# A change to a kernel

A Trainium2 kernel in Tile for eight cores. Each change is traced through the code before it is run; then its result is given, and at the end why.

## The inputs

From the reference program:

~~~python
D_MODEL = 1024
BATCH = 1
SEQ = 2048
DEPTH = 1
N_HEADS = 16
N_KV_HEADS = 4
HEAD_DIM = 64
ATTN_WIDTH = N_HEADS * HEAD_DIM
KV_WIDTH = N_KV_HEADS * HEAD_DIM
WINDOW = 128
BLOCK = 128
REL_BUCKETS = 32
REL_MAX_DIST = 128
NEG_INF = -1e30
HYENA_WIDTH = 1024
HYENA_ORDER = 2
SHORT_CONV = 3
FILTER_EMB = 33
FILTER_HIDDEN = 64
DECAY_FAST = 0.3
DECAY_SLOW = 1.5
DECAY_TARGET = 1e-2
N_BRANCHES = 2
SPLIT_SIZES = (ATTN_WIDTH, KV_WIDTH, KV_WIDTH, ATTN_WIDTH,
               (HYENA_ORDER + 1) * HYENA_WIDTH, HYENA_WIDTH, N_BRANCHES * D_MODEL)
IN_COLS = ATTN_WIDTH + 2 * KV_WIDTH + ATTN_WIDTH + (HYENA_ORDER + 1) * HYENA_WIDTH + HYENA_WIDTH + N_BRANCHES * D_MODEL
DEEPNORM_ALPHA = (2 * DEPTH) ** 0.25
DEEPNORM_BETA = (8 * DEPTH) ** -0.25
LN_EPS = 1e-5
kernel_name = "hybrid_swa_hyena_deepnorm_encoder"
_drawn_inputs = setup_float32
def setup_float32(seed: int = 0) -> dict:
    key = jax.random.key(0)
    ks = jax.random.split(key, 24)
    f32 = jnp.float32
    nrm = lambda k, shape, sc: jax.random.normal(k, shape, f32) * sc
    L_ = DEPTH
    C3 = (HYENA_ORDER + 1) * HYENA_WIDTH
    return {
        "x": nrm(ks[0], (BATCH, SEQ, D_MODEL), 1.0),
        "w_in": nrm(ks[1], (L_, D_MODEL, IN_COLS), D_MODEL ** -0.5),
        "rel_bias": nrm(ks[2], (REL_BUCKETS, N_HEADS), 0.5),
        "attn_sink": nrm(ks[3], (L_, N_HEADS), 0.5),
        "conv_w": nrm(ks[4], (L_, SHORT_CONV, C3), SHORT_CONV ** -0.5),
        "conv_b": nrm(ks[5], (L_, C3), 0.01),
        "filt_w1": nrm(ks[6], (L_, FILTER_EMB, FILTER_HIDDEN), FILTER_EMB ** -0.5),
        "filt_b1": nrm(ks[7], (L_, FILTER_HIDDEN), 0.1),
        "filt_w2": nrm(ks[8], (L_, FILTER_HIDDEN, FILTER_HIDDEN), FILTER_HIDDEN ** -0.5),
        "filt_b2": nrm(ks[9], (L_, FILTER_HIDDEN), 0.1),
        "filt_w3": nrm(ks[10], (L_, FILTER_HIDDEN, FILTER_HIDDEN), FILTER_HIDDEN ** -0.5),
        "filt_b3": nrm(ks[11], (L_, FILTER_HIDDEN), 0.1),
        "filt_w4": nrm(ks[12], (L_, FILTER_HIDDEN, 2 * HYENA_WIDTH), 0.05 * FILTER_HIDDEN ** -0.5),
        "filt_freq": 1.0 + nrm(ks[13], (L_, FILTER_HIDDEN), 0.05),
        "hyena_skip": nrm(ks[14], (L_, HYENA_WIDTH), 1.0),
        "w_branch_attn": nrm(ks[15], (L_, ATTN_WIDTH, D_MODEL), DEEPNORM_BETA * ATTN_WIDTH ** -0.5),
        "w_branch_hyena": nrm(ks[16], (L_, HYENA_WIDTH, D_MODEL), DEEPNORM_BETA * HYENA_WIDTH ** -0.5),
        "w_out": nrm(ks[17], (L_, D_MODEL, D_MODEL), DEEPNORM_BETA * D_MODEL ** -0.5),
        "ln_g": 1.0 + nrm(ks[18], (L_, D_MODEL), 0.01),
        "ln_b": nrm(ks[19], (L_, D_MODEL), 0.01),
    }
def setup_float32(seed=0):
    import zlib
    import numpy as np
    out = dict(_drawn_inputs(seed))
    spreads = {}
    factors = {'rel_bias': 8.0,
     'attn_sink': 8.0,
     'conv_b': 31.504,
     'filt_b1': 8.0,
     'filt_b2': 7.515,
     'filt_b3': 7.564,
     'filt_freq': 8.0,
     'w_branch_attn': 4.906,
     'ln_g': 33.704,
     'ln_b': 32.981}
    for name, (base, spread) in spreads.items():
        noise = np.random.default_rng([zlib.crc32(name.encode()), seed]).standard_normal(out[name].shape)
        drawn = base * np.exp(spread * noise) if base else spread * noise
        out[name] = __import__('jax').numpy.asarray(drawn.astype(out[name].dtype))
    for name, factor in factors.items():
        out[name] = (out[name] * factor).astype(out[name].dtype)
    return out
def setup_inputs():
    return {k: jnp.asarray(v).astype(jnp.bfloat16) for k, v in setup_float32(0).items()}
~~~

## The kernel

This version passes the check below. Parts that the changes do not touch are left out, as marked.

~~~python
import math
import ml_dtypes
import numpy as np
import concourse.bass as bass
from concourse import mybir
from concourse.replica_groups import PhysicalAddress, get_dma_mask_from_physical, logical_to_physical_core_id
BF = mybir.dt.bfloat16
F32 = mybir.dt.float32
AF = mybir.ActivationFunctionType
ALU = mybir.AluOpType
AX = mybir.AxisListType
bf16 = ml_dtypes.bfloat16
RG = [list(range(8))]
SEQ = 2048
ALPHA = 2.0 ** 0.25
NEG = -1e30
ROUND = 1.5 * 2.0 ** 23
def input_shard_spec():
    return {"x": (None, ("core_a", "core_b", "hbm"), None)}
def _t5_bucket(rel):
    half, max_exact = 16, 8
    ret = (rel > 0).astype(np.int32) * half
    n = np.abs(rel)
    n_safe = np.maximum(n, 1).astype(np.float32)
    large = max_exact + (np.log(n_safe / max_exact) / math.log(128 / max_exact) * (half - max_exact)).astype(np.int32)
    large = np.minimum(large, half - 1)
    return (ret + np.where(n < max_exact, n, large)).astype(np.int32)
def _constants():
# ... lines 29 to 50 left out
    c1col = np.stack([c1.reshape(4, 128).T, -c1.reshape(4, 128).T], 1).reshape(128, 8) / 2048.0
    rows = c1[None]
# ... lines 53 to 73 left out
    sel[np.arange(128) % 64, np.arange(128)] = 1.0
    ids = np.concatenate([eye, eye, -eye, eye[::-1], sel], 1)
    rel = np.arange(512) - 255
    oh = np.zeros((33, 512))
# ... lines 78 to 81 left out
    c = lambda a, dt=bf16: np.ascontiguousarray(a.astype(dt))
    return dict(ft=c(ft), it=c(it), c1col=c(c1col), rows=c(rows), feat=c(feat, f32), dec=c(d), ids=c(ids), oh=c(oh))
def kernel(tc, ins, outs):
    nc = tc.nc
    out = outs[0]
    cn = {k: nc.inline_tensor(v, name="hk_" + k) for k, v in _constants().items()}
    bvec = nc.dram_tensor("hk_bvec", [2, 512], BF)
    x = ins["x"][0]
    w_in = ins["w_in"][0].rearrange("(k p) c -> p k c", p=128)
    gpid = nc.gpsimd.partition_id()
    ds = bass.ds
    sdma, gdma, adma = nc.sync.dma_start, nc.gpsimd.dma_start, nc.scalar.dma_start
    with tc.sbuf_pool(name="big", bufs=1) as big, tc.sbuf_pool(name="cst", bufs=1) as cst, \
            tc.sbuf_pool(name="t4", bufs=8) as t4p, tc.sbuf_pool(name="wk", bufs=2) as wk, \
            tc.psum_pool(name="pmm", bufs=2) as pmm, tc.psum_pool(name="ptr", bufs=1) as ptr, \
            tc.psum_pool(name="psc", bufs=2) as psc, tc.psum_pool(name="pft", bufs=2) as pft, \
            tc.psum_pool(name="ppv", bufs=1) as ppv:
        def t4(name, shape=(128, SEQ), dt=BF):
            return t4p.tile(list(shape), dt, name=name, tag="t4")
        KB = 1024
        oA, oB, oC, oD, oE, oG, oM = 0, 32 * KB, 56 * KB, 80 * KB, 94 * KB, 110 * KB, 118 * KB
        epos = [oC]
        def early(name, shape, dt):
            nb = int(np.prod(shape[1:])) * (4 if dt == F32 else 2)
            t = big.tile(list(shape), dt, name=name, offset=epos[0])
            epos[0] += (nb + 31) // 32 * 32
            assert epos[0] <= oD
            return t
        xT = big.tile([128, 8, 4, 8, 64], BF, name="xT", offset=oA)
        ft = big.tile([128, 12288], BF, name="ftab", offset=oB)
        fte = ft[:, 0:4096].rearrange("p (b j s f) -> p b j s f", b=2, j=2, s=2)
        fto = ft[:, 4096:].rearrange("p (j s i a f) -> p j s i a f", j=4, s=2, i=4, a=2)
        wA = big.tile([128, 7, 8, 128], BF, name="wA", offset=oD)
        gates = big.tile([128, 16, 256], BF, name="gates", offset=oG)
        mg = big.tile([128, 8, 256], BF, name="mg", offset=oM)
        xmine = cst.tile([128, 4, 8, 64], BF, name="xmine")
        xs = [big.tile([128, 1024], BF, name=f"xs{j}", offset=oE + 8 * KB + 2 * KB * j) for j in range(2)]
        GB = {0: 4608, 1: 3584, 2: 2560, 3: 5632, 4: 0, 6: 1536}
        def load_w(g):
            if g == 5:
                half = (pid // 2) * 64
                sdma(out=wA[:, 5, :, 0:64], in_=w_in[:, :, ds(1024 + half, 64)])
                sdma(out=wA[:, 5, :, 64:128], in_=w_in[:, :, ds(1280 + half, 64)])
            else:
                sdma(out=wA[:, g, :, :], in_=w_in[:, :, ds(GB[g] + pid * 128, 128)])
        wb = {}
        def load_wb(d2):
            wb[d2] = big.tile([128, 8, 256], BF, name=f"wb{d2}", offset=oE + 4 * KB * (d2 % 4))
            c = 6656 + 256 * d2
            sdma(out=wb[d2][:], in_=w_in[:, :, c:c + 256])
        ids = cst.tile([128, 640], BF, name="ids")
        ident = ids[:, 0:128]
        adma(out=ident, in_=cn["ids"][:, 0:128])
        for j in range(2):
            sdma(out=xs[j][:], in_=x[128 * j:128 * j + 128, :])
        pid = nc.sync.partition_id()
        warm = cst.tile([1, 8], F32, name="warm")
        nc.vector.memset(warm[:], 0.0)
        nc.scalar.activation(warm[:], warm[:], AF.Silu)
        load_w(0)
        load_w(1)
        mrow = early("mrow", [32, 128], BF)
        nc.vector.memset(mrow[:], 0.0)
        prow = early("prow", [32, 128], BF)
        nc.vector.memset(prow[:], 0.0)
        cw = ins["conv_w"][0].rearrange("j (g c) -> j g c", g=3)
        cb = ins["conv_b"].rearrange("a (g c) -> a g c", g=3)
        w1b = early("w1b", [33, 64], BF)
        adma(out=w1b[:], in_=ins["filt_w1"][0])
        for i, nm in enumerate(["filt_b1", "filt_b2", "filt_b3", "filt_freq"]):
            n = 2 if i >= 2 else 1
            adma(out=mrow[i:i + 1, 0:64 * n].rearrange("a (n c) -> a n c", n=n),
                 in_=ins[nm][:, :].unsqueeze(1).to_broadcast([1, n, 64]))
        feat = early("feat", [33, 256], F32)
        gdma(out=feat[:], in_=cn["feat"][ds(gpid, 1)].rearrange("a p f -> (a p) f"))
        w2b = early("w2b", [64, 64], BF)
        adma(out=w2b[:], in_=ins["filt_w2"][0])
        w3b = early("w3b", [64, 2, 64], BF)
        adma(out=w3b[:], in_=ins["filt_w3"][0].unsqueeze(1).to_broadcast([64, 2, 64]))
        for j in range(3):
            gdma(out=prow[3 * j:3 * j + 3, :], in_=cw[j, :, ds(gpid * 128, 128)])
        gdma(out=prow[9:12, :], in_=cb[0, :, ds(gpid * 128, 128)])
        rb = early("rb", [33, 2], BF)
        nc.vector.memset(rb[:], 1.0)
        gdma(out=rb[0:32, :], in_=ins["rel_bias"][:, ds(gpid * 2, 2)])
        oh = early("oh", [33, 512], BF)
        gdma(out=oh[:], in_=cn["oh"][:])
        def mm_psum(name):
            return pmm.tile([128, 512], F32, name=name, tag="mm")
        def ft_psum(name):
            return pft.tile([128, 512], F32, name=name, tag="ft")
        def gate_unit(d2):
            ps = mm_psum("gps")
            for a in range(2):
                for k in range(8):
                    nc.tensor.matmul(ps[:, 256 * a:256 * a + 256], wb[d2][:, k, 128 * a:128 * a + 128],
                                     xmine[:, :, k, :], start=(k == 0), stop=(k == 7))
            nc.scalar.activation(gates[:, 2 * d2:2 * d2 + 2, :].rearrange("p a b -> p (a b)"), ps[:], AF.Tanh, scale=0.5)
        with tc.manual_schedule(engines={mybir.EngineType.PE}):
            for j in range(2):
                tp = (ptr, psc)[j].tile([128, 8, 128], BF, name="xtp", tag=("tr", "sc")[j])
                for k in range(8):
                    nc.tensor.transpose(tp[:, k, :], xs[j][:, 128 * k:128 * k + 128], ident)
                for h in range(2):
                    (nc.vector.tensor_copy if h == 0 else nc.scalar.copy)(xmine[:, 2 * j + h], tp[:, :, 64 * h:64 * h + 64])
            nc.vector.tensor_copy(wA[:, 4, 0, 0:1], xmine[:, 3, 0, 0:1])
            with tc.collective(replica_groups=RG, shared_outs=[xT[:]], sems=4) as cc:
                incs = []
                for i in range(4):
                    incs.append(cc.remote_dma_broadcast_einops(xT[:, :, i], xmine[:, i], remote_sem=cc.sems[i],
                                                               repeat="R p k f -> S p R k f"))
                for i in range(4):
                    cc.wait_inc(cc.sems[i], incs[i], acquire=[xT[:, :, i]])
            for g in (4, 5):
                load_w(g)
            sink = cst.tile([128, 2], BF, name="sink")
            sdma(out=ids[:, 128:640], in_=cn["ids"][:, 128:640])
            sdma(out=sink[:], in_=ins["attn_sink"][0:1, ds(pid * 2, 2)].to_broadcast([128, 2]))
            w4 = early("w4", [128, 256], BF)
            w4d = ins["filt_w4"][0]
            sdma(out=w4[0:64, 0:128], in_=w4d[:, ds(pid * 128, 128)])
            sdma(out=w4[64:128, 0:128], in_=w4d[:, ds(1024 + pid * 128, 128)])
            skip = cst.tile([1, 128], BF, name="skip")
            sdma(out=skip[:], in_=ins["hyena_skip"][:, ds(pid * 128, 128)])
            load_w(6)
            rows = cst.tile([1, 512], BF, name="rows")
            sdma(out=rows[:], in_=cn["rows"][:])
            c1col = cst.tile([128, 8], BF, name="c1col")
            sdma(out=c1col[:], in_=cn["c1col"][:])
            dec = cst.tile([128, 16, 128], BF, name="dec", tag="dec")
            sdma(out=dec[:], in_=cn["dec"][ds(pid, 1)].rearrange("a p j c -> (a p) j c"))
            load_w(2)
            load_w(3)
            for q in range(6):
                sdma(out=ft[:, 2048 * q:2048 * q + 2048], in_=cn["ft"][:, 2048 * q:2048 * q + 2048])
            for d2 in range(4):
                load_wb(d2)
            def proj(g, q):
                ps = mm_psum("pj")
                for k in range(8):
                    nc.tensor.matmul(ps[:], wA[:, g, k, :], xT[:, 2 * q:2 * q + 2, :, k, :],
                                     start=(k == 0), stop=(k == 7))
                return ps
            par = cst.tile([128, 32], F32, name="par")
            mpar = cst.tile([128, 32], F32, name="mpar")
            def small_params(row, dst):
                pp = ptr.tile([128, 8, 128], BF, name="pp", tag="tr")
                nc.tensor.transpose(pp[:, 0, 0:32], row[:, :], ids[0:32, 0:32])
                nc.vector.tensor_copy(dst[:], pp[:, 0, 0:32])
            conv_in = {}
            def conv_u(g):
                u = early("u", [128, SEQ + 2], BF) if g < 2 else t4("u", (128, SEQ + 2))
                nc.gpsimd.memset(u[:, 0:1], 0.0)
                nc.gpsimd.memset(u[:, SEQ + 1:SEQ + 2], 0.0)
                conv_in[g] = u
                return u
            def conv_chunk(g, q):
                u = conv_in[g] if g in conv_in else conv_u(g)
                ps = proj(g, q)
                nc.scalar.copy(u[:, 1 + 512 * q:513 + 512 * q], ps[:])
            def conv_finish(g, gi):
                u = conv_in[g]
                c0 = t4("c0")
                for hh in range(2):
                    cs = slice(1024 * hh, 1024 * hh + 1024)
                    nc.scalar.activation(c0[:, cs], u[:, 1 + 1024 * hh:1025 + 1024 * hh], AF.Identity,
                                         scale=par[:, 3 + gi:4 + gi], bias=par[:, 9 + gi:10 + gi])
                    for tap, o in ((0, 0), (2, 2)):
                        tmp = wk.tile([128, 1024], BF, name="ctmp", tag="th")
# ... lines 251 to 253 left out
                return c0
            qT = t4("qT")
            kT = t4("kT")
            kv = t4("kv")
            vt = cst.tile([128, 16, 64], BF, name="vt")
            def q_chunk(q):
                ps = proj(4, q)
                nc.scalar.mul(qT[:, 512 * q:512 * q + 512], ps[:], 0.125)
            def kv_chunk(q):
                cs = slice(512 * q, 512 * q + 512)
                ps = proj(5, q)
                nc.vector.tensor_copy(kv[:, cs], ps[:])
            def kv_chunk2(q):
                cs = slice(512 * q, 512 * q + 512)
                ps = psc.tile([128, 512], F32, name="kdup", tag="sc")
                nc.tensor.matmul(ps[:], ids[:, 512:640], kv[:, cs], start=True, stop=True)
                nc.scalar.copy(kT[:, cs], ps[:])
                tp = ptr.tile([128, 8, 128], BF, name="vtp", tag="tr")
                for j in range(4):
                    b = 4 * q + j
                    nc.tensor.transpose(tp[:, j, 0:64], kv[64:128, 128 * b:128 * b + 128], ids[64:128, 64:128])
                nc.vector.tensor_copy(vt[:, 4 * q:4 * q + 4, :], tp[:, 0:4, 0:64])
            def silu(g, dst, q):
                ps = proj(g, q)
                nc.scalar.activation(dst[:, 512 * q:512 * q + 512], ps[:], AF.Silu)
            frs = cst.tile([128, 1], F32, name="frs")
            w1 = early("w1", [33, 64], F32)
            w2 = early("w2", [64, 64], F32)
            w3 = early("w3", [64, 128], F32)
            hmine = early("hmine", [128, 256], BF)
            tt_ = early("mlp_t", [128, 256], F32)
            kk_ = early("mlp_k", [128, 256], F32)
            hh_ = early("mlp_h", [64, 256], F32)
            def mlp_prep():
                small_params(mrow, mpar)
                nc.vector.tensor_scalar(frs[:], mpar[:, 3:4], 1.0 / (2 * math.pi), None, op0=ALU.mult)
                nc.vector.tensor_copy(w1[:], w1b[:])
                nc.vector.tensor_copy(w2[:], w2b[:])
                nc.vector.tensor_copy(w3[:], w3b[:].rearrange("p a b -> p (a b)"))
            def mlp_layer(l):
                w, np_ = [(w1, 64), (w2, 64), (w3, 128)][l]
                ps = ppv.tile([128, 512], F32, name="mlp", tag="pv")
                nc.tensor.matmul(ps[0:np_, 0:256], w[:], (feat if l == 0 else hh_)[:], start=True, stop=True)
                nc.vector.tensor_scalar(tt_[0:np_], ps[0:np_, 0:256], mpar[0:np_, l:l + 1], frs[0:np_],
                                        op0=ALU.add, op1=ALU.mult)
                nc.vector.tensor_scalar(kk_[0:np_], tt_[0:np_], ROUND, None, op0=ALU.add)
                nc.vector.tensor_scalar(kk_[0:np_], kk_[0:np_], ROUND, None, op0=ALU.subtract)
                nc.vector.tensor_sub(tt_[0:np_], tt_[0:np_], kk_[0:np_])
                nc.scalar.activation(hh_[:] if l < 2 else hmine[:], tt_[0:np_], AF.Sin, scale=6.2831845)
            uv = [conv_u(g)[:, 1:SEQ + 1].rearrange("p (r i f) -> p r i f", r=8, i=4) for g in range(2)]
            def conv_piece(g, i):
                ps = mm_psum("pj")
                for k in range(8):
                    nc.tensor.matmul(ps[:], wA[:, g, k, :], xT[:, :, i, k, :], start=(k == 0), stop=(k == 7))
                (nc.scalar.copy if g == 0 else nc.vector.tensor_copy)(uv[g][:, :, i, :],
                                                                      ps[:].rearrange("p (r f) -> p r f", r=8))
            mlp_prep()
            mlp_layer(0)
            conv_piece(0, 0)
            mlp_layer(1)
            conv_piece(1, 0)
            mlp_layer(2)
            conv_piece(0, 1)
            conv_piece(1, 1)
            small_params(prow, par)
            for i in (2, 3):
                conv_piece(0, i)
                conv_piece(1, i)
            h3 = early("h3", [128, 8, 256], BF)
            with tc.collective(replica_groups=RG, shared_outs=[h3[:]], sems=1) as cc:
                (r0,) = cc.sems
                inc = cc.remote_dma_broadcast_einops(h3[:], hmine[:], remote_sem=r0, repeat="R p f -> S p R f")
                cc.wait_inc(r0, inc, acquire=[h3[:]])
            ps = ppv.tile([128, 512], F32, name="bvp", tag="pv")
            nc.tensor.matmul(ps[0:2, :], rb[:], oh[:], start=True, stop=True)
            bv = early("bv", [2, 512], BF)
            nc.vector.tensor_copy(bv[:], ps[0:2, :])
            gdma(out=bvec[:, :], in_=bv[:])
            biasr = early("biasr", [128, 2, 384], BF)
            for h in range(2):
                gdma(out=biasr[:, h, :], in_=bass.AP(bvec, 512 * h, [[1, 128], [1, 384]]))
# ... lines 335 to 342 left out
            bias = cst.tile([128, 2, 384], BF, name="bias")
            for h in range(2):
                ps = ft_psum("bflip")
                nc.tensor.matmul(ps[:, 0:384], ids[:, 384:512], biasr[:, h, :], start=True, stop=True)
                nc.vector.tensor_copy(bias[:, h, :], ps[:, 0:384])
            nsink = cst.tile([128, 2], F32, name="nsink")
            nc.vector.tensor_scalar(nsink[:], sink[:], -1.0, None, op0=ALU.mult)
            kv_chunk2(3)
            z = hvc
# ... lines 352 to 354 left out
            dt = cst.tile([128, 8, 4, 128], BF, name="dt", tag="dtpm")
            w4v = w4[:].rearrange("p (s c) -> p s c", s=2)
            h3f = h3[:].rearrange("p a b -> p (a b)")
            def samples(pr, half, jj):
                ps = ft_psum("hg")
                psv = ps[:].rearrange("p (a s c) -> p a s c", a=2, s=2)
                for a in range(2):
                    m = (pr * 2 + half) * 4 + jj + a
                    rhs = w4v if half == 0 else w4v[:, ::-1, :]
                    nc.tensor.matmul(psv[:, a], h3f[:, 128 * m:128 * m + 128], rhs, start=True, stop=True)
                m0 = (pr * 2 + half) * 4 + jj
                dv = dec[:, m0:m0 + 2, :].unsqueeze(2).to_broadcast([128, 2, 2, 128])
                o = dt[:, pr * 4 + jj:pr * 4 + jj + 2]
                o = o[:, :, 0:4:3, :] if half == 0 else o[:, :, 1:3, :]
                nc.vector.tensor_tensor(o, psv, dv, op=ALU.mult)
            def sample_fix():
                ps = ft_psum("hx")
                nc.tensor.matmul(ps[0:1, 0:256], h3f[:, 0:1], w4[:], start=True, stop=True)
                hrow = early("hrow", [1, 256], F32)
                nc.vector.tensor_copy(hrow[:], ps[0:1, 0:256])
                nc.vector.tensor_add(hrow[:, 0:128], hrow[:, 0:128], hrow[:, 128:256])
                nc.vector.scalar_tensor_tensor(dt[0:1, 0, 0], skip[:], 2.0, hrow[:, 0:128], op0=ALU.mult, op1=ALU.add)
                nc.vector.tensor_copy(dt[0:1, 0, 3], dt[0:1, 0, 1])
                nc.vector.memset(dt[0:1, 0, 1], 0.0)
            kf = cst.tile([128, 4, 2, 512], BF, name="kf")
            eo, bfn = [], [0]
            def butterfly(pe, po, dst):
                if not eo:
                    eot = cst.tile([128, 4, 512], BF, name="eo", tag="dec")
# ... lines 384 to 388 left out
                ev = wk.tile([128, 512], BF, name="ev", bufs=1)
# ... lines 390 to 394 left out
            def k_even(i):
                fs = slice(128 * i, 128 * i + 128)
                pe = ft_psum("kpe")
                for b in range(2):
                    o = pe[:, 256 * b:256 * b + 256]
                    for j in range(2):
                        dd = dt[:, 2 * b + j]
                        for s in range(2):
                            nc.tensor.matmul(o, fte[:, b, j, s, fs], dd[:, 2 * s:2 * s + 2].rearrange("p s c -> p (s c)"),
                                             start=(j == 0 and s == 0), stop=(j == 1 and s == 1))
                kst[i] = pe
            def k_odd(i):
                po = ft_psum("kpo")
                for a in range(2):
                    o = po[:, 256 * a:256 * a + 256]
                    for j in range(4):
                        dd = dt[:, 4 + j]
                        for s in range(2):
                            nc.tensor.matmul(o, fto[:, j, s, i, a], dd[:, 2 * s:2 * s + 2].rearrange("p s c -> p (s c)"),
                                             start=(j == 0 and s == 0), stop=(j == 3 and s == 1))
                butterfly(kst[i], po, kf[:, i])
# ... lines 416 to 419 left out
            def a_qk(n):
                kb0, kb1 = max(0, n - 1), min(16, n + 2)
                nb = kb1 - kb0
                nk = 128 * nb
                b0 = 128 * (kb0 - n + 1)
                pool, tag = ((psc, "sc"), (pft, "ft"))[n % 2]
                sc = [pool.tile([128, 512], F32, name="sc", tag=tag) for h in range(2)]
                for h in range(2):
                    nc.tensor.matmul(sc[h][:, 0:nk], qT[64 * h:64 * h + 64, 128 * n:128 * n + 128],
                                     kT[64 * h:64 * h + 64, 128 * kb0:128 * kb1], start=True, stop=True)
                Ps, Ss = [], []
                for h in range(2):
                    S = wk.tile([128, 385], F32, name="S", bufs=2)
                    nm = wk.tile([128, 1], F32, name="nm", bufs=3)
                    nc.gpsimd.tensor_copy(S[:, nk:nk + 1], nsink[:, h:h + 1])
                    nc.vector.tensor_tensor_reduce(S[:, 0:nk], sc[h][:, 0:nk], bias[:, h, b0:b0 + nk], -1.0,
                                                   nsink[:, h:h + 1], op0=ALU.add, op1=ALU.min, accum_out=nm[:])
                    Ss.append((S, nm))
                for h in range(2):
                    S, nm = Ss[h]
                    P = wk.tile([128, 385], BF, name="P", bufs=4)
                    sm = wk.tile([128, 1], F32, name="sm")
                    nc.scalar.activation(P[:, 0:nk + 1], S[:, 0:nk + 1], AF.Exp, bias=nm[:], scale=-1.0, accum_out=sm[:])
                    rs = wk.tile([128, 1], F32, name="rs")
                    nc.vector.reciprocal(rs[:], sm[:])
                    nc.vector.tensor_scalar(P[:, 0:nk], P[:, 0:nk], rs[:], None, op0=ALU.mult)
                    Ps.append(P)
                blk[n] = (kb0, nb, Ps)
            def a_tr(n):
                kb0, nb, Ps = blk[n]
                tp = ptr.tile([128, 8, 128], BF, name="ptp", tag="tr")
                PT = wk.tile([128, 6, 128], BF, name="PT")
                for h in range(2):
                    for b in range(nb):
                        nc.tensor.transpose(tp[:, h * nb + b, :], Ps[h][:, 128 * b:128 * b + 128], ident)
                nc.scalar.copy(PT[:, 0:2 * nb, :], tp[:, 0:2 * nb, :])
                blk[n] = (kb0, nb, PT)
            pvt = {}
            def a_pv(n):
                kb0, nb, PT = blk[n]
                n4, nn = n // 4, n % 4
                if nn == 0:
                    pvt[n4] = ppv.tile([128, 512], F32, name="pv", tag="pv")
                pv = pvt[n4]
                for b in range(nb):
                    for h in range(2):
                        nc.tensor.matmul(pv[64 * h:64 * h + 64, 128 * nn:128 * nn + 128], vt[:, kb0 + b, :],
                                         PT[:, h * nb + b, :], start=(b == 0), stop=(b == nb - 1),
                                         skip_group_check=True)
                if nn == 3:
                    nc.vector.tensor_tensor(yA[:, 512 * n4:512 * n4 + 512], pv[:], ag[:, 512 * n4:512 * n4 + 512],
                                            op=ALU.mult)
            nc.scalar.copy(w4[:, 128:256], w4[:, 0:128])
            nc.vector.tensor_scalar(w4[64:128, 128:256], w4[64:128, 128:256], -1.0, None, op0=ALU.mult)
            zt = t4("zt", (128, 8, 2, 128))
            def z_fold(pr, jj):
                ps = ft_psum("zf")
                for a in range(2):
                    m = jj + a
                    t0, st = (512 * (m % 2) + 2 * (m // 2), 4) if pr == 0 else (256 * m + 1, 2)
                    n = 127 * st + 1
                    o = ps[:, 256 * a:256 * a + 256]
                    nc.tensor.matmul(o, z[:, 1024 + t0:1024 + t0 + n:st], ids[:, 0:256], start=True, stop=False)
                    nc.tensor.matmul(o, zr[:, t0:t0 + n:st], ids[:, 128:384], start=False, stop=True)
                nc.scalar.copy(zt[:, pr * 4 + jj:pr * 4 + jj + 2].rearrange("p a s c -> p (a s c)"), ps[:])
            def z_zero():
                ps = ft_psum("z0")
                nc.tensor.matmul(ps[0:1, 0:256], z[:, 0:1], ids[:, 128:384], start=True, stop=True)
                nc.vector.tensor_copy(z0[:], ps[0:1, 0:256])
                nc.vector.tensor_copy(zt[0:1, 0, 1], ps[0:1, 128:256])
            z0 = cst.tile([1, 256], BF, name="z0")
            pm = cst.tile([128, 8, 2, 256], BF, name="pm", tag="dtpm")
            pme, pmo = pm[:, 0:4], pm[:, 4:8]
            def z_pair(i):
                fs = slice(128 * i, 128 * i + 128)
                pe = ft_psum("zpe")
                for b in range(2):
                    for s in range(2):
                        o = pe[:, 256 * b + 128 * s:256 * b + 128 * s + 128]
                        for j in range(2):
                            nc.tensor.matmul(o, fte[:, b, j, s, fs], zt[:, 2 * b + j, s], start=(j == 0),
                                             stop=(j == 1 and (b or s) == 1))
                        if b == 0 and s == 0:
                            nc.tensor.matmul(o, rows[:, fs], z0[:, 0:128], start=False, stop=True)
                po = ft_psum("zpo")
                for a in range(2):
                    for s in range(2):
                        o = po[:, 256 * a + 128 * s:256 * a + 128 * s + 128]
                        for j in range(4):
                            nc.tensor.matmul(o, fto[:, j, s, i, a], zt[:, 4 + j, s], start=(j == 0), stop=(j == 3))
                xf = wk.tile([128, 2, 512], BF, name="xf")
                butterfly(pe, po, xf)
                t1 = wk.tile([128, 2, 512], BF, name="t1", bufs=1)
                t2 = wk.tile([128, 2, 512], BF, name="t2", bufs=1)
                v4 = lambda t: t.rearrange("p h (a s c) -> p (h a) s c", a=2, s=2)
                nc.vector.tensor_mul(t1[:], xf[:], kf[:, i])
                nc.vector.tensor_mul(v4(t2[:]), v4(xf[:]), v4(kf[:, i])[:, :, ::-1, :])
                a1, a2, y4 = v4(t1[:]), v4(t2[:]), v4(xf[:])
                nc.vector.tensor_sub(y4[:, :, 0, :], a1[:, :, 0, :], a1[:, :, 1, :])
                nc.vector.tensor_add(y4[:, :, 1, :], a2[:, :, 0, :], a2[:, :, 1, :])
                nc.vector.tensor_add(t1[:, 0], xf[:, 0], xf[:, 1])
                nc.vector.tensor_sub(pmo[:, i].rearrange("p a s -> p (a s)"), xf[:, 0], xf[:, 1])
                nc.vector.tensor_add(pme[:, i, 0], t1[:, 0, 0:256], t1[:, 0, 256:512])
                nc.vector.tensor_sub(pme[:, i, 1], t1[:, 0, 0:256], t1[:, 0, 256:512])
            silu(6, ag, 0)
            for half in range(2):
                for jj in (0, 2):
                    samples(0, half, jj)
            silu(6, ag, 1)
            for half in range(2):
                for jj in (0, 2):
                    samples(1, half, jj)
            sample_fix()
            for q in (2, 3):
                silu(6, ag, q)
                z_fold(q - 2, 0)
                z_fold(q - 2, 2)
            z_zero()
            def k_pair(i):
                k_even(i)
                k_odd(i)
            it = big.tile([128, 12288], BF, name="itab", offset=oC)
            for q in range(6):
                sdma(out=it[:, 2048 * q:2048 * q + 2048], in_=cn["it"][:, 2048 * q:2048 * q + 2048])
            ite = it[:, 0:4096].rearrange("p (i s b n) -> p i s b n", i=4, s=2, b=2)
            ito = it[:, 4096:].rearrange("p (i a s n) -> p i a s n", i=4, a=2, s=2)
            for i in range(4):
                k_pair(i)
                if i == 3:
                    silu(3, sg, 2)
                    a_qk(0)
                z_pair(i)
                if i < 3:
                    silu(3, sg, (0, 1, 3)[i])
            conv_chunk(2, 0)
            a_qk(1)
            conv_chunk(2, 1)
            yh = t4("yh")
            ic = {}
            def inv_zero():
                p0 = mm_psum("ip0")
                for i in range(4):
                    for cs in range(2):
                        nc.tensor.matmul(p0[:, 0:1], pme[:, i, 0, 128 * cs:128 * cs + 128],
                                         c1col[:, 4 * cs + i:4 * cs + i + 1], start=(i == 0 and cs == 0),
                                         stop=(i == 3 and cs == 1))
                nc.vector.tensor_copy(yh[:, 0:1], p0[:, 0:1])
            def inv_mm(pr, s):
                ps = mm_psum("inv")
                cs = slice(128 * s, 128 * s + 128)
                if pr == 0:
                    for b in range(2):
                        for i in range(4):
                            nc.tensor.matmul(ps[:, 256 * b:256 * b + 256], pme[:, i, b, cs], ite[:, i, s, b, :],
                                             start=(i == 0), stop=(i == 3))
                else:
                    for i in range(4):
                        for a in range(2):
                            nc.tensor.matmul(ps[:], pmo[:, i, a, cs], ito[:, i, a, s, :], start=(i == 0 and a == 0),
                                             stop=(i == 3 and a == 1))
                if s == 0:
                    ec = wk.tile([128, 512], F32, name="ec", tag="th")
# ... lines 582 to 591 left out
                else:
                    nc.vector.tensor_sub(yh[:, 1:1024:2][:, ::-1], ec[:], pn[:])
                    nc.vector.tensor_add(yh[:, 1025:2048:2], ec[:], pn[:])
            yAall = t4("yAall", (128, 8, 256))
            yHall = t4("yHall", (128, 8, 256))
            yHx = {}
            def exchange(cc, sem, src, dst):
                inc = cc.remote_dma_broadcast_einops(dst[:], src[:].rearrange("p (s f) -> p s f", s=8), remote_sem=sem,
                                                     rearrange="R p S f -> S p R f")
                cc.wait_inc(sem, inc, acquire=[dst[:]])
            def finish_h():
                yH = yHx["c"]
                nc.vector.tensor_mul(yH[:], yH[:], sg[:])
                nc.vector.tensor_mul(yH[:], yh[:], yH[:])
                with tc.collective(replica_groups=RG, shared_outs=[yHall[:]], sems=1) as cc:
                    exchange(cc, cc.sems[0], yH, yHall)
            wbo = []
            def load_branches():
                for i, nm in enumerate(["w_branch_attn", "w_branch_hyena"]):
                    t = big.tile([128, 8, 1024], BF, name=nm, offset=oA + 16 * KB * i)
                    for k in range(0, 8, 2):
                        sdma(out=t[:, k:k + 2], in_=ins[nm][0].rearrange("(k p) c -> p k c", p=128)[:, k:k + 2])
                    wbo.append(t)
            units = []
            for q in (2, 3):
                units.append((2.1, lambda q=q: conv_chunk(2, q)))
            units.append((0, load_branches))
            units.append((0, lambda: yHx.update(c=conv_finish(2, 0))))
            units.append((0.2, inv_zero))
            units.append((1.1, lambda: inv_mm(0, 0)))
            units.append((1.1, lambda: inv_mm(0, 1)))
            units.append((2.1, lambda: inv_mm(1, 0)))
            units.append((2.1, lambda: inv_mm(1, 1)))
# ... lines 625 to 632 left out
            def fill(upto):
                while units and done[0] < upto:
                    d, f = units.pop(0)
                    f()
                    done[0] += d
            for n in range(16):
                a_tr(n)
                if n < 14:
                    a_qk(n + 2)
                fill(total * (n + 1) / 16 if n < 15 else 1e9)
                a_pv(n)
            wout = big.tile([128, 8, 1024], BF, name="wout", offset=oE)
            for k in range(0, 8, 2):
                sdma(out=wout[:, k:k + 2], in_=ins["w_out"][0].rearrange("(k p) c -> p k c", p=128)[:, k:k + 2])
            lgb = t4("lgb", (128, 2, 1024))
            lng, lnb = lgb[:, 0], lgb[:, 1]
            sdma(out=lng, in_=ins["ln_g"][0:1, :].to_broadcast([128, 1024]))
            sdma(out=lnb, in_=ins["ln_b"][0:1, :].to_broadcast([128, 1024]))
            xr = {}
            CH = [(0, 128), (128, 64), (192, 64)]
            for c, (t0, nt) in enumerate(CH):
                xr[c] = t4(f"xr{c}", (128, 1024))
                sdma(out=xr[c][0:nt], in_=x[t0:t0 + nt, :])
            epst = cst.tile([128, 1], F32, name="epst")
            nc.vector.tensor_scalar(epst[:], gates[:, 15, 255:256], 0.0, 4.0 * 1e-5, op0=ALU.mult, op1=ALU.add)
            nc.scalar.activation(warm[:, 0:1], epst[0:1], AF.Sqrt)
            ov = out[0].rearrange("(r t) c -> t r c", r=8)
            every = [big.tile([128, 8, 1024], BF, name=f"every{c}", offset=oB + 16 * KB * c) for c in range(3)]
            def branch_mm(ps, i, ysrc, d0, n, ts_):
                nt = ts_.stop - ts_.start
                for a in range(n):
                    for k in range(8):
                        nc.tensor.matmul(ps[:, nt * a:nt * a + nt], wbo[i][:, k, 128 * (d0 + a):128 * (d0 + a) + 128],
                                         ysrc[:, k, ts_], start=(k == 0), stop=(k == 7))
            def branch_h(d0):
                ps = mm_psum("bph")
                branch_mm(ps, 1, yHall, d0, 2, slice(0, 256))
                nc.vector.scalar_tensor_tensor(mg[:, d0:d0 + 2, :], gates[:, 8 + d0:10 + d0, :], 1.0,
                                               ps[:].rearrange("p (a b) -> p a b", a=2), op0=ALU.add, op1=ALU.mult)
            def branch_a(c, t0, nt):
                ts_ = slice(t0, t0 + nt)
                npk = 512 // nt
                for d0 in range(0, 8, npk):
                    ps = mm_psum("bps")
                    branch_mm(ps, 0, yAall, d0, npk, ts_)
                    m = wk.tile([128, npk, nt], BF, name="mh", tag="xf")
                    nc.vector.scalar_tensor_tensor(m[:], gates[:, d0:d0 + npk, ts_], 1.0,
                                                   ps[:].rearrange("p (a b) -> p a b", a=npk),
                                                   op0=ALU.add, op1=ALU.mult)
                    nc.vector.tensor_add(mg[:, d0:d0 + npk, ts_], mg[:, d0:d0 + npk, ts_], m[:])
            fins = {}
            def project(c, t0, nt):
                ts_ = slice(t0, t0 + nt)
                rt = t4("rt", (128, 1024), F32)
                st = wk.tile([128, 2, 6], F32, name="st")
                for hf in range(2):
                    po = psc.tile([128, 512], F32, name="po", tag="sc")
                    for d in range(8):
                        nc.tensor.matmul(po[0:nt], mg[:, d, ts_], wout[:, d, 512 * hf:512 * hf + 512],
                                         start=(d == 0), stop=(d == 7))
                    hs = slice(512 * hf, 512 * hf + 512)
                    nc.vector.scalar_tensor_tensor(rt[0:nt, hs], xr[c][0:nt, hs],
                                                   2.0 * ALPHA, po[0:nt], op0=ALU.mult, op1=ALU.add)
                    nc.vector.bn_stats(st[0:nt, hf], rt[0:nt, hs])
                mv = wk.tile([128, 2], F32, name="mv")
                nc.vector.bn_aggr(mv[0:nt], st[0:nt].rearrange("p a b -> p (a b)"))
                rstd = wk.tile([128, 1], F32, name="rstd")
                nc.scalar.activation(rstd[0:nt], mv[0:nt, 1:2], AF.Sqrt, bias=epst[0:nt])
                nc.vector.reciprocal(rstd[0:nt], rstd[0:nt])
                fin = t4("fin", (128, 1024))
                nc.vector.scalar_tensor_tensor(rt[0:nt], rt[0:nt], mv[0:nt, 0:1], lng[0:nt],
                                               op0=ALU.subtract, op1=ALU.mult)
                nc.vector.scalar_tensor_tensor(fin[0:nt], rt[0:nt], rstd[0:nt], lnb[0:nt], op0=ALU.mult, op1=ALU.add)
                fins[c] = fin
            def send(c, t0, nt):
                fin, dst = fins[c], every[c]
                for arm in tc.SwitchCoreId([mybir.EngineType.Pool]):
                    r = arm.logical % 8
                    to = logical_to_physical_core_id(arm.logical - r, arm.node_id_4, trn_type="TRN2")
                    pa = PhysicalAddress.from_phys(to)
                    cc.remote_dma(dst[0:nt, r], fin[0:nt], remote_sem=cc.sems[1 + c], pid=pa.pnc, routing_id=pa.rid,
                                  dma_engine_mask=get_dma_mask_from_physical(int(arm) % 128, to))
                    if r == 0:
                        total = 0
                        for r2 in range(8):
                            frm = logical_to_physical_core_id(arm.logical + r2, arm.node_id_4, trn_type="TRN2")
                            total += get_dma_mask_from_physical(frm, to).bit_count()
                        cc.wait_inc(cc.sems[1 + c], total, acquire=[dst[0:nt]])
                with tc.If(pid == 0):
                    for r in range(0, 8, 4):
# ... lines 723 to 737 left out
~~~

## The check

Each version is built for the chip and then run in the instruction-level simulator with its race detector on. The run must end, and the outputs must be finite and agree with the reference within bounds. A version can fail by a data race, a semaphore race, a deadlock, NaN or inf, wrong values, a read of memory that it has not written, or a refusal by the build. The simulator fills memory that was never written with NaN and refuses most reads of bytes that still belong to an earlier tile. Tile gives a tile its slot at its first write; tiles of one tag take their slots in the order in which the code first writes them, while other ready work may be reordered; a deadlock over slots is found when the kernel is built.

## Change 1, to the kernel above

~~~diff
--- before.py
+++ after.py
@@ -111,7 +111,8 @@
         ft = big.tile([128, 12288], BF, name="ftab", offset=oB)
         fte = ft[:, 0:4096].rearrange("p (b j s f) -> p b j s f", b=2, j=2, s=2)
         fto = ft[:, 4096:].rearrange("p (j s i a f) -> p j s i a f", j=4, s=2, i=4, a=2)
-        wA = big.tile([128, 7, 8, 128], BF, name="wA", offset=oD)
+        wA = {g: big.tile([128, 8, 128], BF, name=f"wA{g}", offset=oD + 2 * KB * i)
+              for i, g in enumerate((2, 3, 0, 1, 4, 5, 6))}
         gates = big.tile([128, 16, 256], BF, name="gates", offset=oG)
         mg = big.tile([128, 8, 256], BF, name="mg", offset=oM)
         xmine = cst.tile([128, 4, 8, 64], BF, name="xmine")
@@ -120,10 +121,10 @@
         def load_w(g):
             if g == 5:
                 half = (pid // 2) * 64
-                sdma(out=wA[:, 5, :, 0:64], in_=w_in[:, :, ds(1024 + half, 64)])
-                sdma(out=wA[:, 5, :, 64:128], in_=w_in[:, :, ds(1280 + half, 64)])
+                sdma(out=wA[5][:, :, 0:64], in_=w_in[:, :, ds(1024 + half, 64)])
+                sdma(out=wA[5][:, :, 64:128], in_=w_in[:, :, ds(1280 + half, 64)])
             else:
-                sdma(out=wA[:, g, :, :], in_=w_in[:, :, ds(GB[g] + pid * 128, 128)])
+                sdma(out=wA[g][:], in_=w_in[:, :, ds(GB[g] + pid * 128, 128)])
         wb = {}
         def load_wb(d2):
             wb[d2] = big.tile([128, 8, 256], BF, name=f"wb{d2}", offset=oE + 4 * KB * (d2 % 4))
@@ -140,6 +141,19 @@
         nc.scalar.activation(warm[:], warm[:], AF.Silu)
         load_w(0)
         load_w(1)
+        w4 = early("w4", [128, 256], BF)
+        w4d = ins["filt_w4"][0]
+        sdma(out=w4[0:64, 0:128], in_=w4d[:, ds(pid * 128, 128)])
+        sdma(out=w4[64:128, 0:128], in_=w4d[:, ds(1024 + pid * 128, 128)])
+        sdma(out=ids[:, 128:640], in_=cn["ids"][:, 128:640])
+        sink = cst.tile([128, 2], BF, name="sink")
+        sdma(out=sink[:], in_=ins["attn_sink"][0:1, ds(pid * 2, 2)].to_broadcast([128, 2]))
+        skip = cst.tile([1, 128], BF, name="skip")
+        sdma(out=skip[:], in_=ins["hyena_skip"][:, ds(pid * 128, 128)])
+        rows = cst.tile([1, 512], BF, name="rows")
+        sdma(out=rows[:], in_=cn["rows"][:])
+        c1col = cst.tile([128, 8], BF, name="c1col")
+        sdma(out=c1col[:], in_=cn["c1col"][:])
         mrow = early("mrow", [32, 128], BF)
         nc.vector.memset(mrow[:], 0.0)
         prow = early("prow", [32, 128], BF)
@@ -184,7 +198,7 @@
                     nc.tensor.transpose(tp[:, k, :], xs[j][:, 128 * k:128 * k + 128], ident)
                 for h in range(2):
                     (nc.vector.tensor_copy if h == 0 else nc.scalar.copy)(xmine[:, 2 * j + h], tp[:, :, 64 * h:64 * h + 64])
-            nc.vector.tensor_copy(wA[:, 4, 0, 0:1], xmine[:, 3, 0, 0:1])
+            nc.vector.tensor_copy(wA[4][:, 0, 0:1], xmine[:, 3, 0, 0:1])
             with tc.collective(replica_groups=RG, shared_outs=[xT[:]], sems=4) as cc:
                 incs = []
                 for i in range(4):
@@ -194,20 +208,7 @@
                     cc.wait_inc(cc.sems[i], incs[i], acquire=[xT[:, :, i]])
             for g in (4, 5):
                 load_w(g)
-            sink = cst.tile([128, 2], BF, name="sink")
-            sdma(out=ids[:, 128:640], in_=cn["ids"][:, 128:640])
-            sdma(out=sink[:], in_=ins["attn_sink"][0:1, ds(pid * 2, 2)].to_broadcast([128, 2]))
-            w4 = early("w4", [128, 256], BF)
-            w4d = ins["filt_w4"][0]
-            sdma(out=w4[0:64, 0:128], in_=w4d[:, ds(pid * 128, 128)])
-            sdma(out=w4[64:128, 0:128], in_=w4d[:, ds(1024 + pid * 128, 128)])
-            skip = cst.tile([1, 128], BF, name="skip")
-            sdma(out=skip[:], in_=ins["hyena_skip"][:, ds(pid * 128, 128)])
             load_w(6)
-            rows = cst.tile([1, 512], BF, name="rows")
-            sdma(out=rows[:], in_=cn["rows"][:])
-            c1col = cst.tile([128, 8], BF, name="c1col")
-            sdma(out=c1col[:], in_=cn["c1col"][:])
             dec = cst.tile([128, 16, 128], BF, name="dec", tag="dec")
             sdma(out=dec[:], in_=cn["dec"][ds(pid, 1)].rearrange("a p j c -> (a p) j c"))
             load_w(2)
@@ -219,7 +220,7 @@
             def proj(g, q):
                 ps = mm_psum("pj")
                 for k in range(8):
-                    nc.tensor.matmul(ps[:], wA[:, g, k, :], xT[:, 2 * q:2 * q + 2, :, k, :],
+                    nc.tensor.matmul(ps[:], wA[g][:, k, :], xT[:, 2 * q:2 * q + 2, :, k, :],
                                      start=(k == 0), stop=(k == 7))
                 return ps
             par = cst.tile([128, 32], F32, name="par")
@@ -304,7 +305,7 @@
             def conv_piece(g, i):
                 ps = mm_psum("pj")
                 for k in range(8):
-                    nc.tensor.matmul(ps[:], wA[:, g, k, :], xT[:, :, i, k, :], start=(k == 0), stop=(k == 7))
+                    nc.tensor.matmul(ps[:], wA[g][:, k, :], xT[:, :, i, k, :], start=(k == 0), stop=(k == 7))
                 (nc.scalar.copy if g == 0 else nc.vector.tensor_copy)(uv[g][:, :, i, :],
                                                                       ps[:].rearrange("p (r f) -> p r f", r=8))
             mlp_prep()
@@ -488,7 +489,7 @@
                 nc.vector.tensor_copy(z0[:], ps[0:1, 0:256])
                 nc.vector.tensor_copy(zt[0:1, 0, 1], ps[0:1, 128:256])
             z0 = cst.tile([1, 256], BF, name="z0")
-            pm = cst.tile([128, 8, 2, 256], BF, name="pm", tag="dtpm")
+            pm = big.tile([128, 8, 2, 256], BF, name="pm", offset=oD + 4 * KB)
             pme, pmo = pm[:, 0:4], pm[:, 4:8]
             def z_pair(i):
                 fs = slice(128 * i, 128 * i + 128)
@@ -521,20 +522,14 @@
                 nc.vector.tensor_sub(pmo[:, i].rearrange("p a s -> p (a s)"), xf[:, 0], xf[:, 1])
                 nc.vector.tensor_add(pme[:, i, 0], t1[:, 0, 0:256], t1[:, 0, 256:512])
                 nc.vector.tensor_sub(pme[:, i, 1], t1[:, 0, 0:256], t1[:, 0, 256:512])
-            silu(6, ag, 0)
-            for half in range(2):
+            for q in range(4):
+                silu(6, ag, q)
                 for jj in (0, 2):
-                    samples(0, half, jj)
-            silu(6, ag, 1)
-            for half in range(2):
-                for jj in (0, 2):
-                    samples(1, half, jj)
+                    samples(q // 2, q % 2, jj)
+                z_fold(q // 2, 2 * (q % 2))
             sample_fix()
-            for q in (2, 3):
-                silu(6, ag, q)
-                z_fold(q - 2, 0)
-                z_fold(q - 2, 2)
             z_zero()
+            silu(3, sg, 0)
             def k_pair(i):
                 k_even(i)
                 k_odd(i)
@@ -546,11 +541,10 @@
             for i in range(4):
                 k_pair(i)
                 if i == 3:
-                    silu(3, sg, 2)
                     a_qk(0)
                 z_pair(i)
                 if i < 3:
-                    silu(3, sg, (0, 1, 3)[i])
+                    silu(3, sg, i + 1)
             conv_chunk(2, 0)
             a_qk(1)
             conv_chunk(2, 1)
@@ -612,6 +606,18 @@
                     for k in range(0, 8, 2):
                         sdma(out=t[:, k:k + 2], in_=ins[nm][0].rearrange("(k p) c -> p k c", p=128)[:, k:k + 2])
                     wbo.append(t)
+            wout = big.tile([128, 8, 1024], BF, name="wout", offset=oB)
+            for k in range(0, 8, 2):
+                sdma(out=wout[:, k:k + 2], in_=ins["w_out"][0].rearrange("(k p) c -> p k c", p=128)[:, k:k + 2])
+            lgb = t4("lgb", (128, 2, 1024))
+            lng, lnb = lgb[:, 0], lgb[:, 1]
+            sdma(out=lng, in_=ins["ln_g"][0:1, :].to_broadcast([128, 1024]))
+            sdma(out=lnb, in_=ins["ln_b"][0:1, :].to_broadcast([128, 1024]))
+            xr = {}
+            CH = [(0, 128), (128, 64), (192, 64)]
+            for c, (t0, nt) in enumerate(CH):
+                xr[c] = t4(f"xr{c}", (128, 1024))
+                sdma(out=xr[c][0:nt], in_=x[t0:t0 + nt, :])
             units = []
             for q in (2, 3):
                 units.append((2.1, lambda q=q: conv_chunk(2, q)))
@@ -641,23 +647,12 @@
                     a_qk(n + 2)
                 fill(total * (n + 1) / 16 if n < 15 else 1e9)
                 a_pv(n)
-            wout = big.tile([128, 8, 1024], BF, name="wout", offset=oE)
-            for k in range(0, 8, 2):
-                sdma(out=wout[:, k:k + 2], in_=ins["w_out"][0].rearrange("(k p) c -> p k c", p=128)[:, k:k + 2])
-            lgb = t4("lgb", (128, 2, 1024))
-            lng, lnb = lgb[:, 0], lgb[:, 1]
-            sdma(out=lng, in_=ins["ln_g"][0:1, :].to_broadcast([128, 1024]))
-            sdma(out=lnb, in_=ins["ln_b"][0:1, :].to_broadcast([128, 1024]))
-            xr = {}
-            CH = [(0, 128), (128, 64), (192, 64)]
-            for c, (t0, nt) in enumerate(CH):
-                xr[c] = t4(f"xr{c}", (128, 1024))
-                sdma(out=xr[c][0:nt], in_=x[t0:t0 + nt, :])
             epst = cst.tile([128, 1], F32, name="epst")
             nc.vector.tensor_scalar(epst[:], gates[:, 15, 255:256], 0.0, 4.0 * 1e-5, op0=ALU.mult, op1=ALU.add)
             nc.scalar.activation(warm[:, 0:1], epst[0:1], AF.Sqrt)
             ov = out[0].rearrange("(r t) c -> t r c", r=8)
-            every = [big.tile([128, 8, 1024], BF, name=f"every{c}", offset=oB + 16 * KB * c) for c in range(3)]
+            every = [big.tile([128, 8, 1024], BF, name=f"every{c}", offset=o)
+                     for c, o in enumerate((oB + 16 * KB, oB + 32 * KB, oE))]
             def branch_mm(ps, i, ysrc, d0, n, ts_):
                 nt = ts_.stop - ts_.start
                 for a in range(n):
~~~

### Trace

1. Hunks in order.
   - wA: one tile of 7 groups becomes seven tiles of 2 KB from oD, in the order 2,3,0,1,4,5,6. `load_w`, `proj`, `conv_piece` and the one-column copy follow the new names.
   - w4, ids[128:640], sink, skip, rows and c1col: their loads move ahead of the broadcast of xT. w4 becomes the first `early` tile.
   - pm: from cst tag "dtpm" to `big` at oD+4 KB.
   - samples, z_fold and silu(6) are merged into one loop. `sample_fix` now follows all z_folds. silu(3, sg, ·) runs as 0, then 1,2,3.
   - wout goes to oB, and with lgb and xr0..2 (tag t4) is now created and loaded before `units` and the attention loop.
   - every[0..2] go to 48 KB, 64 KB and oE = 94 KB.

2. wA. Each tile is 8·128·2 = 2048 bytes. Offsets in KB are g2 80, g3 82, g0 84, g1 86, g4 88, g5 90, g6 92, ending at 94 = oE. `wA[g][:, k, :]` is [128,128], the same operand as before. `wA[5][:, :, 0:64]` and `64:128` cover group 5. The copy into `wA[4][:, 0, 0:1]` precedes `load_w(4)`, a write after a write on one tile that Tile orders. Every g used (0 to 6) has its load, so no unwritten read arises.

3. Early loads. Is any name used before it is bound? `pid` is set before `load_w(0)`, and `ids`, `early` and `cst` exist above. w4[:, 0:128] is filled by two DMAs, and columns 128:256 by `nc.scalar.copy(w4[:, 128:256], w4[:, 0:128])` before the first `samples`. The early tiles keep their sizes, so the total under `assert epos[0] <= oD` only gets reordered. All of w4's readers are traced before `it` at oC is written, as before.

4. pm covers 8·2·256·2 = 8192 bytes, 84 to 92 KB, which is groups 0, 1, 4 and 5. Are those dead at z_pair(0)? conv_piece reads 0 and 1, and q_chunk and kv_chunk read 4 and 5. Their printed uses feed u, qT and kv, all needed before z or attention; the calls in lines 335 to 342 are unseen. The groups still read later are 3 (silu), 2 (conv_chunk) and 6 (silu 6), at 82, 80 and 92 KB, outside pm. The old tag neighbour dt no longer shares with pm, so cst holds one buffer of 8 KB under "dtpm" as before (dt: 8·4·128·2 = 8192).

5. Merged loop: q=0 gives samples(0,0,·), z_fold(0,0); q=1 gives samples(0,1,·), z_fold(0,2); q=2 gives samples(1,0,·), z_fold(1,0); q=3 gives samples(1,1,·), z_fold(1,2). All of dt and all of zt are written once. `sample_fix` modifies dt[0:1, 0, ·] after both halves of pr=0. `z_zero` overwrites zt[0:1, 0, 1] after z_fold(0,0). Both orders are the needed ones. Each ft PSUM tile is drained within its own unit. For sg, chunk 0 comes before the pairs, then i = 0,1,2 give 1,2,3: four chunks, complete before `finish_h`.

6. wout at 32 to 48 KB overlaps ft (32 to 56 KB). The last reader of ft is z_pair(3), issued earlier, so the DMA waits on a release that does come. every[0] at 48 to 64 and every[1] at 64 to 80 cover the ft tail and itab; itab's readers are the inv_mm units, before. every[2] at 94 to 110 lies over wb, read by the gate units. wbo at 0 to 32 KB is disjoint from wout. No byte overlap with a live tile appears here.

7. The t4 pool: `bufs=8`, all tiles under `tag="t4"`. Can four more tiles be first written before the attention loop? Their writes are sdma calls that stand in code before any unit runs:
   - lgb: `sdma(out=lng, ...)`
   - xr0, xr1, xr2: `sdma(out=xr[c][0:nt], ...)`

   The t4 tiles written earlier and still wanted at that point are:
   - qT: read by `a_qk(n + 2)` up to n=13, so at least until block 15.
   - kT: the same.
   - ag: read at each `if nn == 3` multiply, the last in a_pv(15). Its allocation is in unseen lines, but it is 2048 wide and written by silu.
   - sg: read in `finish_h`; its allocation is unseen too.
   - u of group 2: `t4("u", (128, SEQ + 2))`, written by conv_chunk(2,0) and (2,1), still to be written by the q=2,3 units and read by `conv_finish(2, 0)`.

   kv, z, zr and zt are finished by then and can be released. With ag and sg in t4 that makes five live slots.

8. Count forward in the order of first writes: lgb takes slot 6, xr0 7, xr1 8, and xr2 finds none. What could free one?
   - lgb and xr0, xr1 are read only in `project`, after the loop.
   - u ends with conv_finish, whose c0 = `t4("c0")` has its first write after xr2's in code, so it stands behind xr2 for a slot of the same tag.
   - sg ends in finish_h, which multiplies yH, the c0 of that conv_finish.
   - ag ends with a_pv(15).
   - qT and kT are needed at least until a_qk(15) at n=13.

9. Could a_qk(15) be reached regardless? PE follows the written order, under `tc.manual_schedule(engines={mybir.EngineType.PE})`. Before n=13, fill runs `inv_zero` and the inv_mm units. `inv_zero` drains p0 into yh, a fresh t4 tile behind xr2. p0 comes from pmm with 2 buffers, so mm tiles soon run out: p0 held, then the first inv tiles held, and PE stops at the next mm tile. Separately, a_pv(3) drains pv to yA; if yA is a t4 tile not yet written, it also waits, and the next pvt in ppv (bufs=1) cannot start. So qT and kT are not released.

10. Does step 8 depend on the write order? It does: with lgb and xr first written before c0, the live set during the units would be qT, kT, ag, sg, u, c0, plus four tail tiles: ten for eight slots, at the moment conv_finish reads u and writes c0. No arrangement satisfies that while lgb and xr are first written before c0. Before the change the same moment held qT, kT, ag, sg, u and c0, which fit in eight, with the tail tiles coming after a_pv(15). ag and sg are likely t4 tiles. If one of them lived elsewhere, xr2 would fit as the eighth, but then c0 would need a ninth while u stays live, with u's release depending on c0. Only both being elsewhere would leave room for c0.

11. On the sync queue the branch weights of `load_branches` stand after xr2's DMA in the code, but `tc.manual_schedule` here orders only PE, so they need not queue behind it. This is not a separate fault.

12. Weighing. The address moves, the pm move, the wA split and the merged loop close on printed lines. The early creation of lgb and xr0..2 oversubscribes the t4 tag: xr2 waits for a slot whose release needs c0, yh or later work that itself waits behind xr2. The cycle is static and does not depend on timing, so the build's slot allocation should report it before anything is simulated. The residual doubt is where the unseen lines allocate ag and sg. The forecast is a deadlock over the t4 slots.

Verdict before the run: it deadlocks (chance of passing: 8 in 100).

### Result

The version deadlocked.

~~~text
concourse.bass_interp.DeadlockException: Deadlock detected!
Tile wb4_1751 (needed by I-1752, InstDMACopy from kernel.py::132) is waiting for a slot of tag 'offset=96256 bytes=4096 bufs=1 align_bytes=32' of pool 'big' (bufs=1); all of that tag's slots are held by wb0_235.
Tile wb5_1753 (needed by I-1754, InstDMACopy from kernel.py::132) is waiting for a slot of tag 'offset=100352 bytes=4096 bufs=1 align_bytes=32' of pool 'big' (bufs=1); all of that tag's slots are held by wb1_237.
Tile wb6_1755 (needed by I-1756, InstDMACopy from kernel.py::132) is waiting for a slot of tag 'offset=104448 bytes=4096 bufs=1 align_bytes=32' of pool 'big' (bufs=1); all of that tag's slots are held by wb2_239.
Tile wb7_1757 (needed by I-1758, InstDMACopy from kernel.py::132) is waiting for a slot of tag 'offset=108544 bytes=4096 bufs=1 align_bytes=32' of pool 'big' (bufs=1); all of that tag's slots are held by wb3_241.
Tile xr2_1107 (needed by I-1108, InstDMACopy from kernel.py::620) is waiting for a slot of tag 't4' of pool 't4' (bufs=8); all of that tag's slots are held by ag_546, kT_246, lgb_1100, qT_245, sg_547, u_1045, xr0_1103, xr1_1105.
Tile ctmp_1256 (needed by I-1257, InstTensorScalarPtr from kernel.py::252) is waiting for a slot of tag 'th' of pool 'wk' (bufs=2); all of that tag's slots are held by ctmp_1249, ctmp_1252.
Tile inv_1322 (needed by I-1323, InstMatmult from kernel.py::567) is waiting for a slot of tag 'mm' of pool 'pmm' (bufs=2); all of that tag's slots are held by inv_1272, ip0_1262.
Tile S_1406 (needed by I-1408, InstTensorCopy from kernel.py::435) is waiting for a slot of tag 'S' (without tag= or offset=, a tile's tag is its name) of pool 'wk' (bufs=2); all of that tag's slots are held by S_1366, S_1370.
If the tiles on a line above must be live at the same time, raise bufs= for their tag or give some of them another tag.
If tiles on the same bytes must be live at the same time, give one of them other bytes, for example with offset= or a larger ring window.
[cut]
~~~

## Trying a fix

Steps 7 and 8 found it: `xr2_1107` lacks a `t4` slot, held by `ag_546`, `kT_246`, `qT_245`, `sg_547`, `u_1045`, `lgb_1100`, `xr0_1103`, `xr1_1105`. The early loads need other bytes: `dt`'s finished slot and group 3's 2 KB.

~~~diff
--- before.py
+++ after.py
@@ -610,5 +610,5 @@
             for k in range(0, 8, 2):
                 sdma(out=wout[:, k:k + 2], in_=ins["w_out"][0].rearrange("(k p) c -> p k c", p=128)[:, k:k + 2])
-            lgb = t4("lgb", (128, 2, 1024))
+            lgb = cst.tile([128, 4, 1024], BF, name="lgb", tag="dtpm")
             lng, lnb = lgb[:, 0], lgb[:, 1]
             sdma(out=lng, in_=ins["ln_g"][0:1, :].to_broadcast([128, 1024]))
@@ -617,5 +617,5 @@
             CH = [(0, 128), (128, 64), (192, 64)]
             for c, (t0, nt) in enumerate(CH):
-                xr[c] = t4(f"xr{c}", (128, 1024))
+                xr[c] = lgb[:, 2 + c] if c < 2 else big.tile([128, 1024], BF, name="xr2", offset=oD + 2 * KB)
                 sdma(out=xr[c][0:nt], in_=x[t0:t0 + nt, :])
             units = []
~~~

No tail load takes a `t4` slot, so the eight tiles of the units fit as before. The 8 KB tile equals `dt`, last read in `k_odd(3)`; `xr2` fills 82 to 84 KB, last read by `silu(3, sg, 3)`. Both uses end earlier in the code, and the space total does not grow. The remaining risk is a fault hidden behind the deadlock, in the new places of `every` or in left-out lines. Chance of passing: 83 in 100.

The patched version passed the check.

The run confirms that, with the four tail tiles out of `t4`, the build finds no deadlock and the outputs pass; the patched version was not run on a chip. It cures the fault and keeps the loads before `units`. "fit as before" and the count of eight rest partly on left-out lines. The `xr2` hunk was not run alone, so its need is not proven. No further place to mend shows in the code.

## Why change 1 failed

The rule of the check decides the case: tiles of one tag are first written in code order. `c0` and `yh` therefore stand behind `xr2`, and freeing `u` or `sg` needs `c0`. Freeing `qT`, `kT` or `ag` needs PE work that follows `inv_1322` in the written order. That tile waits for a `pmm` slot, and `ip0`, which holds one of the two, is drained only into `yh`. `lgb` and the `xr` tiles are read only in `project`, after the loop. In the first kernel their block stood after `a_pv(15)`, where its loads could wait while attention tiles were released; that protected it.

On a chip. The build stops while the instructions are being ordered, so no program exists and nothing reaches a chip.

The trace in hindsight. The forecast of the trace was right. Steps 7 and 8 decided it.

Step 4 is false in "The groups still read later are 3 (silu), 2 (conv_chunk) and 6 (silu 6)": all four `silu(6, ag, q)` calls precede `z_pair(0)`, so only groups 3 and 2 are read later. Step 9 is false in "then the first inv tiles held": with two `pmm` buffers and `ip0` holding one, a single tile, `inv_1272`, is held.

The first result settles that `ag` and `sg` are `t4` tiles, which steps 7 and 10 inferred from left-out lines. Step 9's remark on `yA` rests on a left-out line.

The patched version passed with the `wA` split, the move of `pm`, the merged loop and the new places of `wout` and `every` kept, which agrees with step 12 that these parts hold under the check.

To carry over. When a prefetch moves tiles of a shared tag ahead of a long loop, count that tag's live tiles at the new first write. If the count exceeds `bufs`, at least one slot must come free without the waiting tile and without any tile of that tag first written later in the code. Apply the same test to each later tile of the tag that finds the slots full.
